# A change to a kernel

A Trainium2 kernel in Tile for eight cores. Each change is traced through the code before it is run; then its result is given, and at the end why.

## The inputs

From the reference program:

~~~python
D_MODEL = 1024
BATCH = 1
SEQ = 2048
DEPTH = 2
PLE_DIM = 256
RET_HEADS = 4
RET_HEAD_DIM = 128
SB_HEADS = 4
SB_HEAD_DIM = 128
RET_WIDTH = RET_HEADS * RET_HEAD_DIM
SB_WIDTH = SB_HEADS * SB_HEAD_DIM
EVEN_WIDTH = RET_WIDTH + SB_WIDTH
EVEN_PROJ = 4 * RET_WIDTH + 4 * SB_WIDTH
RET_CHUNK = 128
SB_BLOCK = 128
ROPE_BASE = 10000.0
RWKV_HEAD_DIM = 64
RWKV_HEADS = D_MODEL // RWKV_HEAD_DIM
DECAY_LORA = 64
ICLR_LORA = 64
VRES_LORA = 32
N_EVEN = (DEPTH + 1) // 2
N_ODD = DEPTH // 2
N_VRES = max(N_ODD - 1, 0)
RMS_EPS = 1e-6
GN_EPS = 1e-5
LNX_EPS = 64e-5
kernel_name = "hybrid_retention_stickbreak_rwkv7_ple"
_drawn_inputs = setup_float32
def setup_float32(seed: int = 0) -> dict:
    key = jax.random.key(0)
    ks = jax.random.split(key, 32)
    nrm = lambda kk, shape, s: jax.random.normal(kk, shape, jnp.float32) * s
    uni = lambda kk, shape: jax.random.uniform(kk, shape, jnp.float32)
    D = D_MODEL
    return {
        "x": nrm(ks[0], (BATCH, SEQ, D), 1.0),
        "p": nrm(ks[1], (DEPTH, BATCH, SEQ, PLE_DIM), 1.0),
        "norm_gain": 1.0 + nrm(ks[2], (DEPTH, D), 0.1),
        "final_gain": 1.0 + nrm(ks[3], (D,), 0.1),
        "ple_proj": nrm(ks[4], (DEPTH, PLE_DIM, D), PLE_DIM ** -0.5),
        "ple_gate": nrm(ks[5], (DEPTH, D, D), D ** -0.5),
        "even_w_in": nrm(ks[6], (N_EVEN, D, EVEN_PROJ), D ** -0.5),
        "even_w_out": nrm(ks[7], (N_EVEN, EVEN_WIDTH, D), EVEN_WIDTH ** -0.5),
        "ret_gn_gain": 1.0 + nrm(ks[8], (N_EVEN, RET_WIDTH), 0.1),
        "odd_mu": uni(ks[9], (N_ODD, 6, D)),
        "odd_w_in": nrm(ks[10], (N_ODD, 4, D, D), D ** -0.5),
        "odd_w_out": nrm(ks[11], (N_ODD, D, D), D ** -0.5),
        "rwkv_w0": -6.0 + 5.0 * uni(ks[12], (N_ODD, D)),
        "rwkv_w1": nrm(ks[13], (N_ODD, D, DECAY_LORA), D ** -0.5),
        "rwkv_w2": nrm(ks[14], (N_ODD, DECAY_LORA, D), 0.1 * DECAY_LORA ** -0.5),
        "rwkv_a0": nrm(ks[15], (N_ODD, D), 0.1),
        "rwkv_a1": nrm(ks[16], (N_ODD, D, ICLR_LORA), D ** -0.5),
        "rwkv_a2": nrm(ks[17], (N_ODD, ICLR_LORA, D), 0.1 * ICLR_LORA ** -0.5),
        "rwkv_v0": 1.0 + nrm(ks[18], (N_VRES, D), 0.1),
        "rwkv_v1": nrm(ks[19], (N_VRES, D, VRES_LORA), D ** -0.5),
        "rwkv_v2": nrm(ks[20], (N_VRES, VRES_LORA, D), 0.1 * VRES_LORA ** -0.5),
        "rwkv_k_k": 0.85 + nrm(ks[21], (N_ODD, D), 0.1),
        "rwkv_k_a": 1.0 + nrm(ks[22], (N_ODD, D), 0.1),
        "rwkv_r_k": nrm(ks[23], (N_ODD, RWKV_HEADS, RWKV_HEAD_DIM), 0.1),
        "rwkv_lnx_gain": 1.0 + nrm(ks[24], (N_ODD, D), 0.1),
        "rwkv_lnx_bias": nrm(ks[25], (N_ODD, D), 0.02),
    }
def setup_float32(seed=0):
    import zlib
    import numpy as np
    out = dict(_drawn_inputs(seed))
    spreads = {}
    factors = {'rwkv_w1': 8.0,
     'rwkv_w2': 8.0,
     'rwkv_a0': 3.966,
     'rwkv_a1': 3.974,
     'rwkv_a2': 4.009,
     'rwkv_lnx_bias': 8.0}
    for name, (base, spread) in spreads.items():
        noise = np.random.default_rng([zlib.crc32(name.encode()), seed]).standard_normal(out[name].shape)
        drawn = base * np.exp(spread * noise) if base else spread * noise
        out[name] = __import__('jax').numpy.asarray(drawn.astype(out[name].dtype))
    for name, factor in factors.items():
        out[name] = (out[name] * factor).astype(out[name].dtype)
    return out
def setup_inputs():
    return {k: jnp.asarray(v).astype(jnp.bfloat16) for k, v in setup_float32(0).items()}
~~~

## The kernel

This version passes the check below. Parts that the changes do not touch are left out, as marked.

~~~python
import numpy as np
import concourse.bass as bass
from concourse import mybir
from contextlib import ExitStack
from concourse.libnrt import PhysicalAddress, get_dma_mask_from_physical, logical_to_physical_core_id
BF = mybir.dt.bfloat16
F32 = mybir.dt.float32
AF = mybir.ActivationFunctionType
OP = mybir.AluOpType
PSUM = bass.MemoryType.PSUM
G8 = [list(range(8))]
def input_shard_spec():
    return {
        "ret_gn_gain": (None, ("core_a", "core_b")),
        "rwkv_lnx_gain": (None, ("core_a", "core_b", "hbm")),
    }
def _core_consts():
    out = np.zeros((8, 128, 900), np.float64)
    half = 64
    inv = (np.float32(10000.0) ** (-np.arange(half, dtype=np.float32) / np.float32(half))).astype(np.float32)
    ar = np.arange(128)
    for c in range(8):
# ... lines 23 to 46 left out
def _shared_consts():
    P = 128
# ... lines 49 to 71 left out
    def lvl(b):
        return ((tt // (2 * b) == ss // (2 * b)) & ((tt // b) % 2 == 1) & ((ss // b) % 2 == 0)).astype(float)
# ... lines 74 to 78 left out
def kernel(tc, ins, outs):
    nc = tc.nc
    V, A, Pl, T = nc.vector, nc.scalar, nc.gpsimd, nc.tensor
# ... lines 82 to 85 left out
    es = ExitStack()
    def flat(ap, s):
        return ap.rearrange(s)
    with es:
# ... lines 90 to 92 left out
        def open_pool(stack, name, bufs=1):
            return stack.enter_context(tc.tile_pool(name=name, bufs=bufs, reuse_waits="tile"))
# ... lines 95 to 102 left out
        sc = cst.tile([128, 1664], BF, name="sc")
        nc.scalar.dma_start(out=sc[:, 0:128], in_=sc_dram[:, 0:128])
        vr0 = act.tile([2, 1024], BF, name="vr0")
        nc.scalar.dma_start(out=vr0[:], in_=ins["norm_gain"][:, :])
        xn = act.tile([128, 3, 1024], BF, name="xn", tag="xn")
# ... lines 108 to 113 left out
        vr = act.tile([16, 1024], BF, name="vr")
        V.memset(vr[:], 0.0)
        Pl.dma_start(out=vr[2:8, :], in_=ins["odd_mu"][0, :, :])
        for r, nm in ((8, "rwkv_w0"), (9, "rwkv_a0"), (10, "rwkv_k_k"), (11, "rwkv_k_a"), (13, "rwkv_lnx_bias")):
            Pl.dma_start(out=vr[r:r + 1, :], in_=ins[nm][:, :])
        Pl.dma_start(out=vr[12:13, :], in_=ins["rwkv_r_k"][:, :, :].rearrange("a h n -> a (h n)"))
        Pl.dma_start(out=vr[14:15, 0:128], in_=ins["ret_gn_gain"][:, :])
        nc.scalar.dma_start(out=vr[15:16, 0:128], in_=ins["rwkv_lnx_gain"][:, :])
        def load_w(src, tag, n, bufs, eng, pool=None):
            t = (pool or wp).tile([128, 8, n], BF, name=tag, tag=tag, bufs=bufs)
            eng.dma_start(out=t[:], in_=src.rearrange("(k p) f -> p k f", p=128))
            return t
        win = ins["even_w_in"]
        W = {}
        cc = cst.tile([128, 1028], F32, name="cc")
        pn = act.tile([128, 2, 2, 256], BF, name="pn")
        pnh = act.tile([1, 256], BF, name="pnh")
        def load0(q):
            W[q] = load_w(win[0, :, 512 * q:512 * q + 512], "wb", 512, 6, nc.sync)
# ... lines 133 to 140 left out
        def load_ple(l):
            t = wp.tile([128, 2, 1024], BF, name=f"wple{l}", tag=f"wple{l}")
            nc.sync.dma_start(out=t[:], in_=ins["ple_proj"][l].rearrange("(k p) f -> p k f", p=128))
            wple.append(t)
# ... lines 145 to 152 left out
        maskB = sc[:, 1024:1152]
        I64 = sc[:, 1152:1216]
        nm1 = sc[:, 1216:1280]
        sg1T = sc[:, 1280:1344]
        sgl = [sc[:, 1344 + 64 * k:1408 + 64 * k] for k in range(5)]
        epsr = cst.tile([128, 4], F32, name="epsr")
# ... lines 159 to 163 left out
        p2 = pl0.enter_context(tc.tile_pool(name="p2", bufs=3, space=PSUM))
        p1 = pl0.enter_context(tc.tile_pool(name="p1", bufs=2, space=PSUM))
        def ps2(dt=F32):
            return p2.tile([128, 1024 if dt == F32 else 2048], dt, name="ps2", tag="ps2")
        def ps1(dt=F32):
            return p1.tile([128, 512 if dt == F32 else 1024], dt, name="ps1", tag="ps1")
        ss0 = cst.tile([128, 4], F32, name="ss0x")
        V.memset(ss0[:], 1024.0)
        sqx = act.tile([128, 3, 1024], BF, name="sqx", tag="sB")
# ... lines 173 to 180 left out
        vt0 = cst.tile([128, 8, 2], F32, name="vt0")
# ... lines 182 to 185 left out
        hn = a0.tile([128, 8, 258], BF, name="hn", tag="hn")
# ... lines 187 to 197 left out
        def halo_hn():
            V.tensor_tensor(hn[:, :, 256:257], ph[:, 0:8].unsqueeze(2), vt0[:, :, 0:1], op=OP.mult)
        xT = a0.tile([128, 8, 258], BF, name="xT")
        def raw_xT():
            pt = ps2(BF)
            ptv = pt[:].rearrange("p (k t) -> p k t", k=8)
            for k in range(8):
                for t in range(2):
                    T.transpose(ptv[:, k, 128 * t:128 * t + 128], xn[:, t, 128 * k:128 * k + 128], ident)
            A.copy(xT[:, :, 0:256], ptv)
            ph = ps1()
            for k in range(8):
                T.matmul(ph[:, k:k + 1], lhsT=xn[0:1, 2, 128 * k:128 * k + 128], rhs=sc[0:1, 0:1], start=True, stop=True)
            V.tensor_copy(xT[:, :, 256:257], ph[:, 0:8].unsqueeze(2))
        vt = cst.tile([128, 8, 16], F32, name="vt")
        def make_vt():
            pv = ps1(BF)
            for k in range(8):
                T.transpose(pv[:, 16 * k:16 * k + 16], vr[:, 128 * k:128 * k + 128], sc[0:16, 0:16])
            V.tensor_copy(vt[:], pv[:, 0:128].rearrange("p (k v) -> p k v", k=8))
        sA = act.tile([128, 8, 896], BF, name="sA", tag="sA")
        rA = a0.tile([128, 8, 896], BF, name="rA", tag="rA")
        sB = act.tile([128, 8, 640], BF, name="sB", tag="sB")
        rB = a0.tile([128, 8, 640], BF, name="rB", tag="rB")
        def exchange(dst, src):
            with tc.collective(replica_groups=G8, shared_outs=[dst[:]], sems=1) as c:
                (r,) = c.sems
                n = c.remote_dma_broadcast_einops(dst[:], src[:], remote_sem=r, rearrange="R p S f -> S p R f")
                c.wait_inc(r, n, acquire=[dst[:]])
        def nat(q):
            ps = ps2()
            for t in range(2):
                for k in range(8):
                    T.matmul(ps[:, 512 * t:512 * t + 512], lhsT=hn[:, k, 128 * t:128 * t + 128], rhs=W[q][:, k, :], start=(k == 0), stop=(k == 7))
            return ps
        def rope(ps, name):
            o = act.tile([128, 2, 4, 128], BF, name=name, tag="qk")
            t1 = act.tile([128, 2, 4, 128], BF, name="t1", tag="t1")
            t2 = act.tile([128, 2, 4, 128], BF, name="t2", tag="t2")
# ... lines 237 to 246 left out
        def head_tr(src):
            ps = ps1(BF)
            for h in range(4):
                for t in range(2):
                    T.transpose(ps[:, 256 * h + 128 * t:256 * h + 128 * t + 128], src[:, t, h, :], ident)
            return ps
        def dup(buf, o, n):
            bv = buf[:].rearrange("p (h d) f -> p h d f", d=2)
            V.tensor_copy(bv[:, :, 1, o:o + n], bv[:, :, 0, o:o + n])
        def d0(buf, o, n):
            return buf[:].rearrange("p (h d) f -> p h d f", d=2)[:, :, 0, o:o + n]
# ... lines 258 to 273 left out
        def projT(q, w, evac):
            ps = ps2()
            for h in range(4):
                for k in range(8):
                    T.matmul(ps[:, 256 * h:256 * h + 256], lhsT=W[q][:, k, 128 * h:128 * h + 128], rhs=hn[:, k, 0:256], start=(k == 0), stop=(k == 7))
            return ps
# ... lines 280 to 288 left out
        fence = cst.tile([1, 8], BF, name="fence")
# ... lines 290 to 296 left out
        sg0 = a0.tile([128, 8, 258], BF, name="sg0", tag="sg0")
        def gate0(qi, hh):
            q = (3, 7)[qi]
            ps = ps2()
            psv = ps[:].rearrange("p (a f) -> p a f", a=2)
            for a in range(2):
                h = 2 * hh + a
                for k in range(8):
                    T.matmul(psv[:, a, 0:257], lhsT=W[q][:, k, 128 * h:128 * h + 128], rhs=hn[:, k, 0:257], start=(k == 0), stop=(k == 7))
            f = 4 * qi + 2 * hh
            A.activation(sg0[:, f:f + 2, 0:257], psv[:, :, 0:257], AF.Sigmoid)
            V.tensor_tensor(sg0[:, f:f + 2, 0:257], psv[:, :, 0:257], sg0[:, f:f + 2, 0:257], op=OP.mult)
# ... lines 309 to 314 left out
        pT = act0.tile([128, 2, 2, 258], BF, name="pT")
# ... lines 316 to 326 left out
        sR = a0.tile([128, 8, 130], BF, name="sR")
        rR = a0.tile([128, 8, 130], BF, name="rR")
        sS = a0.tile([128, 8, 130], BF, name="sS")
        rS = a0.tile([128, 8, 130], BF, name="rS")
        V.memset(sR[:], 0.0)
        mneg = act.tile([128, 256], BF, name="mneg")
        V.tensor_copy(mneg[:], cc[:, 640:896])
        V.memset(sS[:], 0.0)
        kd = act.tile([128, 8, 2, 128], BF, name="kd")
        for t in range(2):
            V.tensor_scalar(kd[:, :, t, :], rA[:, :, 384 + 128 * t:512 + 128 * t], cc[:, 896 + t:897 + t], None, op0=OP.mult)
        sm = act.tile([128, 8, 2, 128], BF, name="sm", tag="sm")
# ... lines 339 to 350 left out
        Sf = act.tile([128, 7, 128], F32, name="Sf")
# ... lines 352 to 357 left out
        Sb = act.tile([128, 7, 128], BF, name="Sb")
        A.copy(Sb[:], Sf[:])
        qd = act.tile([128, 8, 128], BF, name="qd", tag="qd")
# ... lines 361 to 370 left out
        zero = act.tile([128, 512], BF, name="zero")
# ... lines 372 to 375 left out
        R = [[act.tile([128, 512], BF, name=f"R{h}{v}") for v in range(2)] for h in range(2)]
# ... lines 377 to 382 left out
        def dims(k):
            J, hf = tasks[k]
            i0 = max(J, 4 * hf)
            return J, hf, i0, 4 * hf + 4, (4 * hf + 4 - i0) * 128, (i0 - 4 * hf) * 128
        def s_z(k):
            J, hf, i0, i1, n, c0 = dims(k)
            z = ps2()
            zv = z[:].rearrange("p (b q) -> p b q", b=2)
            for b in (1, 0):
                T.matmul(zv[:, b, 0:n], lhsT=rB[:, J, 128 + 128 * b:256 + 128 * b], rhs=rB[:, i0:i1, 0:128], start=True, stop=False, skip_group_check=True)
                if i0 == J:
                    T.matmul(zv[:, b, 0:128], lhsT=ident, rhs=mneg[:, 128 * b:128 * b + 128], start=False, stop=False, skip_group_check=True)
            st[k] = [zv, None, None, None]
        def s_min(k):
            n = dims(k)[4]
            e1 = sb.tile([128, 2, 512], F32, name="e1", tag="e1")
            V.tensor_scalar(e1[:, :, 0:n], st[k][0][:, :, 0:n], 40.0, None, op0=OP.min)
            st[k][1] = e1
        def s_ln(k):
            n = dims(k)[4]
            e1 = st[k][1]
            A.activation(e1[:, :, 0:n], e1[:, :, 0:n], AF.Exp)
            A.activation(e1[:, :, 0:n], e1[:, :, 0:n], AF.Ln, bias=1.0)
        def s_max(k):
            n = dims(k)[4]
            sp = sb.tile([128, 2, 512], BF, name="sp", tag="sp", bufs=3)
            V.tensor_tensor(sp[:, :, 0:n], st[k][1][:, :, 0:n], st[k][0][:, :, 0:n], op=OP.max)
            st[k][2] = sp
        def s_mm2(k):
            J, hf, i0, i1, n, c0 = dims(k)
            zv, sp = st[k][0], st[k][2]
            for b in (1, 0):
                T.matmul(zv[:, b, 0:n], lhsT=nL, rhs=sp[:, b, 0:n], start=False, stop=False, skip_group_check=True)
                if b == 0:
                    T.matmul(zv[:, b, 0:n], lhsT=nones, rhs=sp[:, 1, 0:n], start=False, stop=False, skip_group_check=True)
            for b in (1, 0):
                T.matmul(zv[:, b, 0:n], lhsT=nones, rhs=R[hf][ver[hf]][:, c0:c0 + n], start=False, stop=True, skip_group_check=True)
        def s_R(k):
            J, hf, i0, i1, n, c0 = dims(k)
            sp = st[k][2]
            if J > 0:
                old, new = R[hf][ver[hf]], R[hf][1 - ver[hf]]
                V.tensor_tensor(new[:, c0:c0 + n], old[:, c0:c0 + n], sp[:, 1, 0:n], op=OP.add)
                V.tensor_tensor(new[:, c0:c0 + n], new[:, c0:c0 + n], sp[:, 0, 0:n], op=OP.add)
                ver[hf] = 1 - ver[hf]
        def s_w(k):
            n = dims(k)[4]
            w = sb.tile([128, 2, 512], BF, name="w", tag="w")
            A.activation(w[:, :, 0:n], st[k][0][:, :, 0:n], AF.Exp)
            st[k][3] = w
        def s_av(k):
            J, hf, i0, i1, n, c0 = dims(k)
            w = st[k][3]
            for b in (1, 0):
                T.matmul(oacc[hf][:, c0:c0 + n], lhsT=rB[:, J, 384 + 128 * b:512 + 128 * b], rhs=w[:, b, 0:n], start=False, stop=(J == 0 and b == 0), skip_group_check=True)
            del st[k]
        W1 = {}
        owin = ins["odd_w_in"]
        def load1(q, hf):
            W1[q, hf] = load_w(owin[0, q, :, 512 * hf:512 * hf + 512], "wb", 512, 6, nc.sync)
        lw1 = wp.tile([128, 8, 128], BF, name="lw1")
        nc.sync.dma_start(out=lw1[:, :, 0:64], in_=ins["rwkv_w1"][0].rearrange("(k p) f -> p k f", p=128))
        nc.sync.dma_start(out=lw1[:, :, 64:128], in_=ins["rwkv_a1"][0].rearrange("(k p) f -> p k f", p=128))
        lw2 = wp.tile([64, 2, 1024], BF, name="lw2")
# ... lines 447 to 450 left out
        o16 = act.tile([128, 1024], BF, name="o16", tag="o16")
# ... lines 452 to 458 left out
        od = act.tile([128, 1024], BF, name="od")
        V.tensor_tensor(od[:], o16[:], pm[:], op=OP.subtract)
        osq = act.tile([128, 1024], BF, name="osq", tag="o16")
# ... lines 462 to 468 left out
        orl = act.tile([128, 1024], F32, name="orl", tag="sm")
        A.activation(orl[:], pvv[:], AF.Ln, bias=epsr[:, 0:1])
        orr = act.tile([128, 1024], BF, name="orr", tag="qd")
        A.activation(orr[:], orl[:], AF.Exp, scale=-0.5)
        NT = len(tasks)
# ... lines 474 to 498 left out
        mx = act.tile([128, 8, 258], BF, name="mx", tag="mx")
        def mix(kind, r2):
            rv2 = r2[:].rearrange("p (h q) f -> p h q f", q=2)
            for pp in range(2):
                V.tensor_tensor(mx[:, 4 * kind:4 * kind + 4, 128 * pp:128 * pp + 128], rv2[:, :, pp, 0:128], sg0[:, 4 * kind:4 * kind + 4, 128 * pp:128 * pp + 128], op=OP.mult)
            V.tensor_tensor(mx[:, 4 * kind:4 * kind + 4, 256:257], rv2[:, :, 1, 128:129], sg0[:, 4 * kind:4 * kind + 4, 256:257], op=OP.mult)
        h1p = act.tile([128, 8, 258], F32, name="h1p", tag="h1p")
        h1b = act.tile([128, 8, 258], BF, name="h1b", tag="h1b")
        ple = act.tile([128, 8, 258], BF, name="ple", tag="ple")
        def pairT(w, rhs, ks, wd, f):
            ps = ps2()
            psv = ps[:].rearrange("p (a f) -> p a f", a=2)
            for a in range(2):
                for n, k in enumerate(ks):
                    T.matmul(psv[:, a, 0:wd], lhsT=w[:, k, 128 * (f + a):128 * (f + a) + 128], rhs=rhs(k), start=(n == 0), stop=(n == len(ks) - 1))
            return psv
# ... lines 515 to 526 left out
        fgb = cst.tile([128, 1024], BF, name="fgb")
# ... lines 528 to 531 left out
        sgg = act.tile([128, 8, 258], BF, name="sgg", tag="sgg")
        h2 = act0.tile([128, 8, 258], BF, name="h2", tag="h2")
        sq1 = act.tile([128, 8, 258], BF, name="sq", tag="sq")
        hn1 = act0.tile([128, 8, 258], BF, name="hn1", tag="hn1")
# ... lines 536 to 546 left out
        ms = act0.tile([128, 260], F32, name="ms", tag="ms")
        A.preload_act_table_set("natural_log_exp_and_others")
        A.activation(ms[:, 0:257], pss[:, 0:257], AF.Ln, scale=1.0 / 1024, bias=epsr[:, 3:4])
        rstd = act0.tile([128, 260], BF, name="rstd", tag="rstd")
# ... lines 551 to 560 left out
        xx = act.tile([128, 8, 256], BF, name="xx")
        V.tensor_tensor(xx[:, :, 1:256], hn1[:, :, 0:255], hn1[:, :, 1:256], op=OP.subtract)
        V.tensor_tensor(xx[:, :, 0:1], hn1[:, :, 256:257], hn1[:, :, 0:1], op=OP.subtract)
        def lerp_scale(pi, on_act):
            xs = act.tile([128, 8, 256], BF, name="xs", tag="xs", bufs=2)
            for k in range(8):
                if on_act:
                    A.mul(xs[:, k, :], xx[:, k, :], vt[:, k, 2 + pi:3 + pi])
                else:
                    V.tensor_scalar(xs[:, k, :], xx[:, k, :], vt[:, k, 2 + pi:3 + pi], None, op0=OP.mult)
            return xs
        def lerp_add(xs):
            V.tensor_tensor(xs[:], xs[:], hn1[:, :, 0:256], op=OP.add)
            return xs
        def lerp(pi):
            return lerp_add(lerp_scale(pi, False))
        big = {}
        def buf(nm, dt=BF, tag=None, pool=None):
            t = (pool or act).tile([128, 8, 256], dt, name=nm, tag=tag or nm)
            big[nm] = t
            return t
# ... lines 582 to 585 left out
        def proj1(xs, q):
            r = []
            for hf in range(2):
                ps = ps2()
                for a in range(4):
                    for k in range(8):
                        T.matmul(ps[:, 256 * a:256 * a + 256], lhsT=W1[q, hf][:, k, 128 * a:128 * a + 128], rhs=xs[:, k, :], start=(k == 0), stop=(k == 7))
                yield hf, ps
        def lora_up(i, src, dst):
            for f in range(0, 8, 4):
                ps = ps2()
                for a in range(4):
                    T.matmul(ps[:, 256 * a:256 * a + 256], lhsT=lw2[:, i, 128 * (f + a):128 * (f + a) + 128], rhs=src[:], start=True, stop=True)
                for a in range(4):
                    A.activation(dst[:, f + a, :], ps[:, 256 * a:256 * a + 256], AF.Sigmoid, bias=vt[:, f + a, 8 + i:9 + i])
        omka = cst.tile([128, 8], F32, name="omka")
        V.tensor_scalar(omka[:], vt[:, :, 11], -1.0, 1.0, op0=OP.mult, op1=OP.add)
        ple1 = act0.tile([128, 2, 1032], BF, name="ple1")
# ... lines 604 to 609 left out
        rsm = act.tile([128, 2048], BF, name="rsm", tag="ksm")
# ... lines 611 to 617 left out
        tw = act.tile([64, 256], BF, name="tw")
# ... lines 619 to 627 left out
        ta = act.tile([64, 256], BF, name="ta")
# ... lines 629 to 638 left out
        sC = act.tile([128, 8, 1296], BF, name="sC")
        rC = a1s.tile([128, 8, 1296], BF, name="rC")
        scf = act.tile([128, 8, 8], F32, name="scf")
# ... lines 642 to 646 left out
        f1 = act.tile([128, 3, 8, 256], BF, name="f1", tag="f1")
# ... lines 648 to 661 left out
        V.tensor_tensor(ksq, kkT, kkT, op=OP.mult)
        pbs = []
        for hf in range(2):
# ... lines 665 to 667 left out
            ksm = act.tile([128, 1024], F32, name="ksm", tag="ksm", bufs=1)
# ... lines 669 to 678 left out
        vT = act.tile([128, 8, 512], BF, name="vT", tag="F1")[:, :, 0:256]
        for hf, ps in proj1(xv, 2):
            A.copy(hv(vT, hf), p4(ps))
        V.tensor_tensor(kkT, kkT, rkn, op=OP.mult)
# ... lines 683 to 687 left out
        xg = act.tile([128, 8, 256], BF, name="xs", tag="xs", bufs=2)
# ... lines 689 to 726 left out
        act = a1s
        pl1 = ExitStack()
        p2 = pl1.enter_context(tc.tile_pool(name="q2", bufs=3, space=PSUM))
        p1 = pl1.enter_context(tc.tile_pool(name="q1", bufs=2, space=PSUM))
        l1c = ExitStack()
        sc2 = open_pool(l1c, "sc2", 3)
        rcf = act.tile([128, 8, 8], F32, name="rcf")
        V.tensor_tensor(rcf[:], rC[:, :, 1280:1288], rC[:, :, 1288:1296], op=OP.add)
        dcy = act.tile([128, 33], F32, name="dcy")
        grf = act.tile([128, 33], F32, name="grf")
        V.memset(grf[:], 0.0)
        V.tensor_copy(grf[:, 0:32].rearrange("p (r n) -> p r n", r=8), rcf[:, :, 4:8])
        V.tensor_tensor(dcy[:, 0:32].rearrange("p (r n) -> p r n", r=8), rcf[:, :, 0:4], grf[:, 1:33].rearrange("p (r n) -> p r n", r=8), op=OP.add)
        A.activation(dcy[:, 0:32], dcy[:, 0:32], AF.Exp, scale=-cdec)
        s4 = wm.tile([128, 8, 256], BF, name="s4")
        r4 = wm.tile([128, 8, 256], BF, name="r4")
        Sst = act.tile([128, 33, 64], BF, name="Sst")
        V.memset(Sst[:, 0, :], 0.0)
        def mk(nm, w, dt=BF, bufs=4):
            return sc2.tile([128, w], dt, name=nm, tag=nm, bufs=bufs)
        b8 = lambda m, w: m.unsqueeze(1).broadcast_to([128, 8, w])
        hj = lambda h, j: 4 * h + j
        q8 = lambda t: t[:].rearrange("p (q t) -> p q t", q=8)
        cj = lambda t: t[:].rearrange("p (c j f) -> p c j f", c=2, j=4)
        qs = [(h, j, c) for j in range(4) for h in range(2) for c in range(2)]
        def group(g):
            def rv(h, j, off, lo, n):
                return rC[64 * h:64 * h + 64, 2 * g + j // 2, off + 128 * (j % 2) + lo:off + 128 * (j % 2) + lo + n]
            def vn(c, j, h):
                o = 1024 + 128 * (j % 2) + 64 * h
                return rC[64 * c:64 * c + 64, 2 * g + j // 2, o:o + 64]
            def kr2(h, j, c):
                o = 128 * (j % 2) + 64 * c
                return rC[64 * h:64 * h + 64, 2 * g + j // 2, 0:512].rearrange("p (a t) -> p a t", a=2)[:, :, o:o + 64]
# ... lines 761 to 764 left out
            AM = mk("AM", 1024)
            AMv = AM[:].rearrange("p (q a t) -> p q a t", q=8, a=2)
            V.tensor_tensor(AM[:].rearrange("p (q f) -> p q f", q=8), psA[:].rearrange("p (q f) -> p q f", q=8), b8(maskA, 128), op=OP.mult)
            IAT = mk("IAT", 512)
            V.tensor_tensor(q8(IAT), AMv[:, :, 0, :], b8(I64, 64), op=OP.add)
            yield 0.5, 1.5, 0
            psC = ps2()
            for (h, j, c) in qs:
                o = 512 * h + 64 * j
                T.matmul(psC[64 * c:64 * c + 64, o:o + 64], lhsT=rv(h, j, 0, 64 * c, 64), rhs=rv(h, j, 512, 64 * c, 64), start=True, stop=True)
            TX = mk("TX", 1024, bufs=5)
            TXv = TX[:].rearrange("p (a q t) -> p a q t", a=2, q=8)
            t0 = mk("Xs", 512)
            V.tensor_tensor(t0[:].rearrange("p (h j t) -> p h j t", h=2, j=4), psC[:].rearrange("p (h j t) -> p h j t", h=2, j=8)[:, :, 0:4, :], nm1.unsqueeze(1).unsqueeze(1).broadcast_to([128, 2, 4, 64]), op=OP.mult)
            V.tensor_tensor(TXv[:, 0], q8(t0), b8(I64, 64), op=OP.add)
            V.tensor_tensor(TXv[:, 1], q8(IAT), b8(sg1T, 64), op=OP.mult)
            yield 0.3, 1.3, 0
            for li in range(5):
                px = ps1()
                for (h, j, c) in qs:
                    q = hj(h, j)
                    T.matmul(px[64 * c:64 * c + 64, 64 * q:64 * q + 64], lhsT=IAT[64 * c:64 * c + 64, 64 * q:64 * q + 64], rhs=TX[64 * c:64 * c + 64, 64 * q:64 * q + 64], start=True, stop=True)
                Xs = mk("Xs", 512)
                V.tensor_tensor(q8(Xs), q8(px), b8(sgl[li], 64), op=OP.mult)
                yield 0.45, 0.65, 0
                if li == 1:
                    psB = ps2()
                    for (h, j, c) in qs:
                        o = 512 * h + 128 * j
                        T.matmul(psB[64 * c:64 * c + 64, o:o + 128].rearrange("p (a t) -> p a t", a=2), lhsT=rv(h, j, 768, 64 * c, 64), rhs=kr2(h, j, c), start=True, stop=True)
                if li == 0:
                    ptr = ps2(BF)
                    for ti, off in enumerate((0, 512, 768)):
# ... lines 798 to 801 left out
                pt2 = ps2()
                for (h, j, c) in qs:
                    q = hj(h, j)
                    rr = slice(64 * c, 64 * c + 64)
                    if li < 4:
                        T.matmul(pt2[rr, 64 * q:64 * q + 64], lhsT=TX[rr, 512 + 64 * q:576 + 64 * q], rhs=Xs[rr, 64 * q:64 * q + 64], start=True, stop=True)
                    T.matmul(pt2[rr, 512 + 64 * q:576 + 64 * q], lhsT=Xs[rr, 64 * q:64 * q + 64], rhs=TX[rr, 512 + 64 * q:576 + 64 * q], start=True, stop=True)
                TX = mk("TX", 1024, bufs=5)
                if li < 4:
                    A.copy(TX[:], pt2[:])
                else:
                    A.copy(TX[:, 512:1024], pt2[:, 512:1024])
                if li == 1:
                    BR = mk("WU", 1024)
                    A.copy(BR[:], psB[:])
                    BM = mk("BM", 1024)
                    Pl.tensor_tensor(BM[:].rearrange("p (q f) -> p q f", q=8), BR[:].rearrange("p (q f) -> p q f", q=8), b8(maskB, 128), op=OP.mult)
                    yield 1.4, 0, 1.9
                elif li == 0:
                    RHS = mk("RHS", 1024)
# ... lines 822 to 825 left out
                    A.mul(nb[:], ptr[:, 512:1024], -1.0)
                    A.copy(kn[:], ptr[:, 1024:1536])
                    yield 2.2, 0, 2.7
                else:
                    yield 0.9, 0, 0.95
            pz = ps1()
            for (h, j, c) in qs:
                q = hj(h, j)
                rr = slice(64 * c, 64 * c + 64)
                T.matmul(pz[rr, 64 * q:64 * q + 64], lhsT=BM[rr, 128 * q:128 * q + 64], rhs=vn(c, j, h), start=True, stop=True)
            A.copy(RHS[:].rearrange("p (q a f) -> p q a f", q=8, a=2)[:, :, 1, :], q8(pz))
            yield 0.45, 0, 0.55
            pw2 = ps2()
            for (h, j, c) in qs:
                q = hj(h, j)
                rr = slice(64 * c, 64 * c + 64)
                T.matmul(pw2[rr, 128 * q:128 * q + 128], lhsT=TX[rr, 512 + 64 * q:576 + 64 * q], rhs=RHS[rr, 128 * q:128 * q + 128], start=True, stop=True)
            WU = mk("WU", 1024)
            A.copy(WU[:], pw2[:])
            yield 0.9, 0, 0.95
            pp = ps2()
            pq2 = ps2()
            rr = lambda c: slice(64 * c, 64 * c + 64)
            for (h, j, c) in qs:
                q = hj(h, j)
                T.matmul(pp[rr(h), 512 * c + 64 * j:512 * c + 64 * j + 64], lhsT=WU[rr(c), 128 * q:128 * q + 64], rhs=nb[rr(c), 128 * j + 64 * h:128 * j + 64 * h + 64], start=True, stop=True)
            for (h, j, c) in qs:
                q = hj(h, j)
                T.matmul(pp[rr(h), 512 * c + 256 + 64 * j:512 * c + 64 * j + 320], lhsT=WU[rr(c), 128 * q:128 * q + 64], rhs=AM[rr(c), 128 * q + 64:128 * q + 128], start=True, stop=True)
            for (h, j, c) in qs:
                q = hj(h, j)
                o = 512 * c + 64 * j
                T.matmul(pq2[rr(h), o:o + 64], lhsT=kn[rr(c), 128 * j + 64 * h:128 * j + 64 * h + 64], rhs=vn(c, j, h), start=True, stop=False)
                T.matmul(pq2[rr(h), o:o + 64], lhsT=nb[rr(c), 128 * j + 64 * h:128 * j + 64 * h + 64], rhs=WU[rr(c), 128 * q + 64:128 * q + 128], start=False, stop=True)
            for (h, j, c) in qs:
                q = hj(h, j)
                o = 512 * c + 256 + 64 * j
                T.matmul(pq2[rr(h), o:o + 64], lhsT=vn(c, j, h), rhs=BM[rr(c), 128 * q + 64:128 * q + 128], start=True, stop=False)
                T.matmul(pq2[rr(h), o:o + 64], lhsT=WU[rr(c), 128 * q + 64:128 * q + 128], rhs=AM[rr(c), 128 * q + 64:128 * q + 128], start=False, stop=True)
            PT = mk("PT", 512, bufs=4)
            pqv = pq2[:].rearrange("p (c a j f) -> p c a j f", c=2, a=2, j=4)
            YI = mk("YI", 512, bufs=4)
            A.copy(cj(YI), pqv[:, :, 1])
            ppv = pp[:].rearrange("p (c a j f) -> p c a j f", c=2, a=2, j=4)
            V.tensor_tensor(cj(PT), ppv[:, :, 0], I64.unsqueeze(1).unsqueeze(1).broadcast_to([128, 2, 4, 64]), op=OP.add)
            R2 = mk("R2", 512, bufs=4)
            rtv = rC[:, 2 * g:2 * g + 2, 256:512].rearrange("p r (j c f) -> p r j c f", j=2, c=2)
            QD = mk("QD", 512)
            dv = dcy[:, 8 * g:8 * g + 8].rearrange("p (j c) -> p c j", c=2).unsqueeze(3).broadcast_to([128, 2, 4, 64])
            V.tensor_tensor(cj(QD), pqv[:, :, 0], dv, op=OP.mult)
            for c in range(2):
                V.tensor_tensor(cj(R2)[:, c].rearrange("p (r j) f -> p r j f", r=2), ppv[:, c, 1].rearrange("p (r j) f -> p r j f", r=2), rtv[:, :, :, c, :], op=OP.add)
            passed.add(g)
            yield 2.2, 2.0, 0.6
            while chained[0] < g:
                yield None
            for j in range(4):
                for c in range(2):
# ... lines 884 to 886 left out
                    for h in range(2):
                        T.matmul(pcn[rr(h), o:o + 64], lhsT=cj(PT)[rr(h), c, j, :], rhs=Sst[rr(h), n, :], start=True, stop=True)
                    V.scalar_tensor_tensor(Sst[:, n + 1, :], pcn[:, o:o + 64], dcy[:, n:n + 1], cj(QD)[:, c, j, :], op0=OP.mult, op1=OP.add)
                    if n == 8 * g + 7:
                        chained[0] = g + 1
                    yield 0.1, 0.15, 0
            py = ps1()
            for (h, j, c) in qs:
                q = hj(h, j)
                o = 256 * c + 64 * j
                T.matmul(py[rr(h), o:o + 64], lhsT=Sst[rr(h), 8 * g + 2 * j + c, :], rhs=cj(R2)[rr(h), c, j, :], start=True, stop=True)
            y16 = mk("y16", 512, bufs=1)
            V.tensor_tensor(y16[:], py[:], YI[:], op=OP.add)
            yield 0.5, 0.65, 0
            pmn = ps1()
            T.matmul(pmn[:], lhsT=bones64, rhs=y16[:], start=True, stop=True)
            yd = mk("yd", 512, bufs=1)
            V.tensor_tensor(yd[:], y16[:], pmn[:], op=OP.subtract)
            ysq = mk("ysq", 512, bufs=1)
            V.tensor_tensor(ysq[:], yd[:], yd[:], op=OP.mult)
            yield 0.4, 1.1, 0
            pvr = ps1()
            T.matmul(pvr[:], lhsT=bones64, rhs=ysq[:], start=True, stop=True)
            yr = mk("yr", 512, F32, 1)
            A.activation(yr[:], pvr[:], AF.Ln, bias=epsr[:, 1:2])
            A.activation(yr[:], yr[:], AF.Exp, scale=-0.5)
            yield 0.4, 0, 1.4
            for c in range(2):
                V.scalar_tensor_tensor(s4[:, 2 * g:2 * g + 2, :].rearrange("p r (j c f) -> p (r j) c f", j=2, c=2)[:, :, c, :], cj(yd)[:, c], vt[:, 0, 15:16], cj(yr)[:, c], op0=OP.mult, op1=OP.mult)
            yield 0, 1.1, 0
        chained = [0]
        passed = set()
        gens = [group(g) for g in range(4)]
        ready = {g: 3.0 * g for g in range(4)}
        blocked = set()
        tp = tv = ta_ = 0.0
        while ready:
            g = min((x for x in ready if x not in blocked), key=lambda x: (max(ready[x], tp), x))
            was = chained[0]
            try:
                cost = next(gens[g])
            except StopIteration:
                del ready[g]
                continue
            if cost is None:
                blocked.add(g)
                continue
            st0 = max(tp, ready[g])
            tp = st0 + cost[0]
            fin = [tp]
            if cost[1]:
                tv = max(tv, tp + 0.2) + cost[1]
                fin.append(tv)
            if cost[2]:
                ta_ = max(ta_, tp + 0.2) + cost[2]
                fin.append(ta_)
            ready[g] = max(fin) + 0.2
            print('MODEL', g, round(st0,1), [round(x,2) for x in cost], round(ready[g],1))
            if chained[0] != was:
                for b in blocked:
                    ready[b] = max(ready[b], ready[g])
                blocked = set()
# ... lines 949 to 956 left out
        zz = act.tile([128, 128], BF, name="zz")
# ... lines 958 to 967 left out
        fo = act.tile([128, 2, 1024], BF, name="fo")
        fall = act.tile([128, 8, 1024], BF, name="fall0")
        fall1 = act.tile([128, 8, 1024], BF, name="fall1")
        A.preload_act_table_set("sigmoid_and_others")
        ss = act.tile([128, 4], F32, name="ssf")
        Pl.memset(fall[:, 1:8, :], 0.0)
        Pl.memset(fall1[:, 1:8, :], 0.0)
        nhalf = act.tile([128, 1], F32, name="nhalf")
# ... lines 976 to 980 left out
        for t in range(2):
# ... lines 982 to 988 left out
            gt = act.tile([128, 1024], BF, name=f"gt{t}", tag=f"gt{t}")
            A.activation(gt[:], pg[:], AF.Sigmoid)
            V.tensor_tensor(gt[:], ple1[:, t, 0:1024], gt[:], op=OP.mult)
            h4 = act.tile([128, 1024], BF, name=f"h4{t}", tag=f"h4{t}")
# ... lines 993 to 1020 left out
~~~

## The check

Each version is built for the chip and then run in the instruction-level simulator with its race detector on. The run must end, and the outputs must be finite and agree with the reference within bounds. A version can fail by a data race, a semaphore race, a deadlock, NaN or inf, wrong values, a read of memory that it has not written, or a refusal by the build. The simulator fills memory that was never written with NaN and refuses most reads of bytes that still belong to an earlier tile. Tile gives a tile its slot at its first write; tiles of one tag take their slots in the order in which the code first writes them, while other ready work may be reordered; a deadlock over slots is found when the kernel is built.

## Change 1, to the kernel above

~~~diff
--- before.py
+++ after.py
@@ -9,6 +9,7 @@
 OP = mybir.AluOpType
 PSUM = bass.MemoryType.PSUM
 G8 = [list(range(8))]
+STEPS = "002011000120101201301102300202130210212311010021030320102030101031321210213213013121223232031232212323331333333232321233"
 def input_shard_spec():
     return {
         "ret_gn_gain": (None, ("core_a", "core_b")),
@@ -726,8 +727,8 @@
         wgate1 = [load_w(ins["ple_gate"][1, :, 512 * a:512 * a + 512], "wb", 512, 6, nc.sync) for a in range(2)]
         act = a1s
         pl1 = ExitStack()
-        p2 = pl1.enter_context(tc.tile_pool(name="q2", bufs=3, space=PSUM))
-        p1 = pl1.enter_context(tc.tile_pool(name="q1", bufs=2, space=PSUM))
+        p2 = pl1.enter_context(tc.tile_pool(name="q2", bufs=2, space=PSUM))
+        p1 = pl1.enter_context(tc.tile_pool(name="q1", bufs=4, space=PSUM))
         l1c = ExitStack()
         sc2 = open_pool(l1c, "sc2", 3)
         rcf = act.tile([128, 8, 8], F32, name="rcf")
@@ -738,6 +739,9 @@
         V.tensor_copy(grf[:, 0:32].rearrange("p (r n) -> p r n", r=8), rcf[:, :, 4:8])
         V.tensor_tensor(dcy[:, 0:32].rearrange("p (r n) -> p r n", r=8), rcf[:, :, 0:4], grf[:, 1:33].rearrange("p (r n) -> p r n", r=8), op=OP.add)
         A.activation(dcy[:, 0:32], dcy[:, 0:32], AF.Exp, scale=-cdec)
+        XL = [sc2.tile([128, 512], BF, name=f"XL{i}", bufs=1) for i in range(5)]
+        for x_ in XL:
+            Pl.tensor_copy(x_[:].rearrange("p (q t) -> p q t", q=8), I64.unsqueeze(1).broadcast_to([128, 8, 64]))
         s4 = wm.tile([128, 8, 256], BF, name="s4")
         r4 = wm.tile([128, 8, 256], BF, name="r4")
         Sst = act.tile([128, 33, 64], BF, name="Sst")
@@ -749,6 +753,7 @@
         q8 = lambda t: t[:].rearrange("p (q t) -> p q t", q=8)
         cj = lambda t: t[:].rearrange("p (c j f) -> p c j f", c=2, j=4)
         qs = [(h, j, c) for j in range(4) for h in range(2) for c in range(2)]
+        rr = lambda c: slice(64 * c, 64 * c + 64)
         def group(g):
             def rv(h, j, off, lo, n):
                 return rC[64 * h:64 * h + 64, 2 * g + j // 2, off + 128 * (j % 2) + lo:off + 128 * (j % 2) + lo + n]
@@ -767,31 +772,38 @@
             V.tensor_tensor(AM[:].rearrange("p (q f) -> p q f", q=8), psA[:].rearrange("p (q f) -> p q f", q=8), b8(maskA, 128), op=OP.mult)
             IAT = mk("IAT", 512)
             V.tensor_tensor(q8(IAT), AMv[:, :, 0, :], b8(I64, 64), op=OP.add)
-            yield 0.5, 1.5, 0
+            yield
             psC = ps2()
             for (h, j, c) in qs:
                 o = 512 * h + 64 * j
                 T.matmul(psC[64 * c:64 * c + 64, o:o + 64], lhsT=rv(h, j, 0, 64 * c, 64), rhs=rv(h, j, 512, 64 * c, 64), start=True, stop=True)
-            TX = mk("TX", 1024, bufs=5)
+            TX = mk("TX", 1024)
             TXv = TX[:].rearrange("p (a q t) -> p a q t", a=2, q=8)
-            t0 = mk("Xs", 512)
+            t0 = mk("t0", 512, bufs=1)
             V.tensor_tensor(t0[:].rearrange("p (h j t) -> p h j t", h=2, j=4), psC[:].rearrange("p (h j t) -> p h j t", h=2, j=8)[:, :, 0:4, :], nm1.unsqueeze(1).unsqueeze(1).broadcast_to([128, 2, 4, 64]), op=OP.mult)
             V.tensor_tensor(TXv[:, 0], q8(t0), b8(I64, 64), op=OP.add)
             V.tensor_tensor(TXv[:, 1], q8(IAT), b8(sg1T, 64), op=OP.mult)
-            yield 0.3, 1.3, 0
+            yield
             for li in range(5):
+                b = 2 << li
+                half = lambda ap, w: ap.rearrange("p (n w b) -> p n w b", w=2, b=b)[:, :, w, :]
+                X = XL[li]
                 px = ps1()
                 for (h, j, c) in qs:
                     q = hj(h, j)
-                    T.matmul(px[64 * c:64 * c + 64, 64 * q:64 * q + 64], lhsT=IAT[64 * c:64 * c + 64, 64 * q:64 * q + 64], rhs=TX[64 * c:64 * c + 64, 64 * q:64 * q + 64], start=True, stop=True)
-                Xs = mk("Xs", 512)
-                V.tensor_tensor(q8(Xs), q8(px), b8(sgl[li], 64), op=OP.mult)
-                yield 0.45, 0.65, 0
-                if li == 1:
-                    psB = ps2()
-                    for (h, j, c) in qs:
-                        o = 512 * h + 128 * j
-                        T.matmul(psB[64 * c:64 * c + 64, o:o + 128].rearrange("p (a t) -> p a t", a=2), lhsT=rv(h, j, 768, 64 * c, 64), rhs=kr2(h, j, c), start=True, stop=True)
+                    T.matmul(px[rr(c), 32 * q:32 * q + 32].rearrange("p (n b) -> p n b", b=b), lhsT=IAT[rr(c), 64 * q:64 * q + 64], rhs=half(TX[rr(c), 64 * q:64 * q + 64], 0), start=True, stop=True)
+                V.tensor_tensor(half(X[:], 0).rearrange("p (q n) b -> p q n b", q=8), px[:, 0:256].rearrange("p (q n b) -> p q n b", q=8, b=b), half(sgl[li], 0).unsqueeze(1).broadcast_to([128, 8, 32 // b, b]), op=OP.mult)
+                yield
+                pt2 = ps1()
+                for (h, j, c) in qs:
+                    q = hj(h, j)
+                    if li < 4:
+                        T.matmul(pt2[rr(c), 32 * q:32 * q + 32].rearrange("p (n b) -> p n b", b=b), lhsT=TX[rr(c), 512 + 64 * q:576 + 64 * q], rhs=half(X[rr(c), 64 * q:64 * q + 64], 0), start=True, stop=True)
+                    T.matmul(pt2[rr(c), 256 + 32 * q:288 + 32 * q].rearrange("p (n b) -> p n b", b=b), lhsT=X[rr(c), 64 * q:64 * q + 64], rhs=half(TX[rr(c), 512 + 64 * q:576 + 64 * q], 1), start=True, stop=True)
+                if li < 4:
+                    A.copy(half(TX[:, 0:512], 0), pt2[:, 0:256].rearrange("p (n b) -> p n b", b=b))
+                A.copy(half(TX[:, 512:1024], 1), pt2[:, 256:512].rearrange("p (n b) -> p n b", b=b))
+                yield
                 if li == 0:
                     ptr = ps2(BF)
                     for ti, off in enumerate((0, 512, 768)):
@@ -799,25 +811,6 @@
                             o = 512 * ti + 128 * j
                             src = rC[:, 2 * g + j // 2, off + 128 * (j % 2):off + 128 * (j % 2) + 128]
                             T.transpose(ptr[:, o:o + 128], src, ident)
-                pt2 = ps2()
-                for (h, j, c) in qs:
-                    q = hj(h, j)
-                    rr = slice(64 * c, 64 * c + 64)
-                    if li < 4:
-                        T.matmul(pt2[rr, 64 * q:64 * q + 64], lhsT=TX[rr, 512 + 64 * q:576 + 64 * q], rhs=Xs[rr, 64 * q:64 * q + 64], start=True, stop=True)
-                    T.matmul(pt2[rr, 512 + 64 * q:576 + 64 * q], lhsT=Xs[rr, 64 * q:64 * q + 64], rhs=TX[rr, 512 + 64 * q:576 + 64 * q], start=True, stop=True)
-                TX = mk("TX", 1024, bufs=5)
-                if li < 4:
-                    A.copy(TX[:], pt2[:])
-                else:
-                    A.copy(TX[:, 512:1024], pt2[:, 512:1024])
-                if li == 1:
-                    BR = mk("WU", 1024)
-                    A.copy(BR[:], psB[:])
-                    BM = mk("BM", 1024)
-                    Pl.tensor_tensor(BM[:].rearrange("p (q f) -> p q f", q=8), BR[:].rearrange("p (q f) -> p q f", q=8), b8(maskB, 128), op=OP.mult)
-                    yield 1.4, 0, 1.9
-                elif li == 0:
                     RHS = mk("RHS", 1024)
                     RHv = RHS[:].rearrange("p (h j a f) -> p h j a f", h=2, j=4, a=2)
                     nb = mk("nb", 512)
@@ -825,60 +818,64 @@
                     A.copy(RHv[:, :, :, 0, :], ptr[:, 0:512].rearrange("p (j h f) -> p h j f", j=4, h=2))
                     A.mul(nb[:], ptr[:, 512:1024], -1.0)
                     A.copy(kn[:], ptr[:, 1024:1536])
-                    yield 2.2, 0, 2.7
-                else:
-                    yield 0.9, 0, 0.95
-            pz = ps1()
-            for (h, j, c) in qs:
-                q = hj(h, j)
-                rr = slice(64 * c, 64 * c + 64)
-                T.matmul(pz[rr, 64 * q:64 * q + 64], lhsT=BM[rr, 128 * q:128 * q + 64], rhs=vn(c, j, h), start=True, stop=True)
-            A.copy(RHS[:].rearrange("p (q a f) -> p q a f", q=8, a=2)[:, :, 1, :], q8(pz))
-            yield 0.45, 0, 0.55
+                    yield
+                if li == 1:
+                    psB = ps2()
+                    for (h, j, c) in qs:
+                        o = 512 * h + 128 * j
+                        T.matmul(psB[64 * c:64 * c + 64, o:o + 128].rearrange("p (a t) -> p a t", a=2), lhsT=rv(h, j, 768, 64 * c, 64), rhs=kr2(h, j, c), start=True, stop=True)
+                    BR = mk("WU", 1024)
+                    A.copy(BR[:], psB[:])
+                    BM = mk("BM", 1024)
+                    Pl.tensor_tensor(BM[:].rearrange("p (q f) -> p q f", q=8), BR[:].rearrange("p (q f) -> p q f", q=8), b8(maskB, 128), op=OP.mult)
+                    yield
+                if li == 3:
+                    pz = ps1()
+                    for (h, j, c) in qs:
+                        q = hj(h, j)
+                        T.matmul(pz[rr(c), 64 * q:64 * q + 64], lhsT=BM[rr(c), 128 * q:128 * q + 64], rhs=vn(c, j, h), start=True, stop=True)
+                    A.copy(RHS[:].rearrange("p (q a f) -> p q a f", q=8, a=2)[:, :, 1, :], q8(pz))
+                    yield
             pw2 = ps2()
             for (h, j, c) in qs:
                 q = hj(h, j)
-                rr = slice(64 * c, 64 * c + 64)
-                T.matmul(pw2[rr, 128 * q:128 * q + 128], lhsT=TX[rr, 512 + 64 * q:576 + 64 * q], rhs=RHS[rr, 128 * q:128 * q + 128], start=True, stop=True)
+                T.matmul(pw2[rr(c), 128 * q:128 * q + 128], lhsT=TX[rr(c), 512 + 64 * q:576 + 64 * q], rhs=RHS[rr(c), 128 * q:128 * q + 128], start=True, stop=True)
             WU = mk("WU", 1024)
             A.copy(WU[:], pw2[:])
-            yield 0.9, 0, 0.95
+            yield
             pp = ps2()
             pq2 = ps2()
-            rr = lambda c: slice(64 * c, 64 * c + 64)
             for (h, j, c) in qs:
                 q = hj(h, j)
                 T.matmul(pp[rr(h), 512 * c + 64 * j:512 * c + 64 * j + 64], lhsT=WU[rr(c), 128 * q:128 * q + 64], rhs=nb[rr(c), 128 * j + 64 * h:128 * j + 64 * h + 64], start=True, stop=True)
             for (h, j, c) in qs:
                 q = hj(h, j)
-                T.matmul(pp[rr(h), 512 * c + 256 + 64 * j:512 * c + 64 * j + 320], lhsT=WU[rr(c), 128 * q:128 * q + 64], rhs=AM[rr(c), 128 * q + 64:128 * q + 128], start=True, stop=True)
-            for (h, j, c) in qs:
-                q = hj(h, j)
                 o = 512 * c + 64 * j
                 T.matmul(pq2[rr(h), o:o + 64], lhsT=kn[rr(c), 128 * j + 64 * h:128 * j + 64 * h + 64], rhs=vn(c, j, h), start=True, stop=False)
                 T.matmul(pq2[rr(h), o:o + 64], lhsT=nb[rr(c), 128 * j + 64 * h:128 * j + 64 * h + 64], rhs=WU[rr(c), 128 * q + 64:128 * q + 128], start=False, stop=True)
+            PT = mk("PT", 512)
+            ppv = pp[:].rearrange("p (c a j f) -> p c a j f", c=2, a=2, j=4)
+            pqv = pq2[:].rearrange("p (c a j f) -> p c a j f", c=2, a=2, j=4)
+            V.tensor_tensor(cj(PT), ppv[:, :, 0], I64.unsqueeze(1).unsqueeze(1).broadcast_to([128, 2, 4, 64]), op=OP.add)
+            QD = mk("QD", 512)
+            dv = dcy[:, 8 * g:8 * g + 8].rearrange("p (j c) -> p c j", c=2).unsqueeze(3).broadcast_to([128, 2, 4, 64])
+            V.tensor_tensor(cj(QD), pqv[:, :, 0], dv, op=OP.mult)
+            yield
+            for (h, j, c) in qs:
+                q = hj(h, j)
+                T.matmul(pp[rr(h), 512 * c + 256 + 64 * j:512 * c + 64 * j + 320], lhsT=WU[rr(c), 128 * q:128 * q + 64], rhs=AM[rr(c), 128 * q + 64:128 * q + 128], start=True, stop=True)
             for (h, j, c) in qs:
                 q = hj(h, j)
                 o = 512 * c + 256 + 64 * j
                 T.matmul(pq2[rr(h), o:o + 64], lhsT=vn(c, j, h), rhs=BM[rr(c), 128 * q + 64:128 * q + 128], start=True, stop=False)
                 T.matmul(pq2[rr(h), o:o + 64], lhsT=WU[rr(c), 128 * q + 64:128 * q + 128], rhs=AM[rr(c), 128 * q + 64:128 * q + 128], start=False, stop=True)
-            PT = mk("PT", 512, bufs=4)
-            pqv = pq2[:].rearrange("p (c a j f) -> p c a j f", c=2, a=2, j=4)
-            YI = mk("YI", 512, bufs=4)
-            A.copy(cj(YI), pqv[:, :, 1])
-            ppv = pp[:].rearrange("p (c a j f) -> p c a j f", c=2, a=2, j=4)
-            V.tensor_tensor(cj(PT), ppv[:, :, 0], I64.unsqueeze(1).unsqueeze(1).broadcast_to([128, 2, 4, 64]), op=OP.add)
-            R2 = mk("R2", 512, bufs=4)
+            R2 = mk("R2", 512)
             rtv = rC[:, 2 * g:2 * g + 2, 256:512].rearrange("p r (j c f) -> p r j c f", j=2, c=2)
-            QD = mk("QD", 512)
-            dv = dcy[:, 8 * g:8 * g + 8].rearrange("p (j c) -> p c j", c=2).unsqueeze(3).broadcast_to([128, 2, 4, 64])
-            V.tensor_tensor(cj(QD), pqv[:, :, 0], dv, op=OP.mult)
             for c in range(2):
                 V.tensor_tensor(cj(R2)[:, c].rearrange("p (r j) f -> p r j f", r=2), ppv[:, c, 1].rearrange("p (r j) f -> p r j f", r=2), rtv[:, :, :, c, :], op=OP.add)
-            passed.add(g)
-            yield 2.2, 2.0, 0.6
-            while chained[0] < g:
-                yield None
+            YI = mk("YI", 512)
+            A.copy(cj(YI), pqv[:, :, 1])
+            yield
             for j in range(4):
                 for c in range(2):
                     pcn = ps1()
@@ -887,9 +884,7 @@
                     for h in range(2):
                         T.matmul(pcn[rr(h), o:o + 64], lhsT=cj(PT)[rr(h), c, j, :], rhs=Sst[rr(h), n, :], start=True, stop=True)
                     V.scalar_tensor_tensor(Sst[:, n + 1, :], pcn[:, o:o + 64], dcy[:, n:n + 1], cj(QD)[:, c, j, :], op0=OP.mult, op1=OP.add)
-                    if n == 8 * g + 7:
-                        chained[0] = g + 1
-                    yield 0.1, 0.15, 0
+                    yield
             py = ps1()
             for (h, j, c) in qs:
                 q = hj(h, j)
@@ -897,55 +892,26 @@
                 T.matmul(py[rr(h), o:o + 64], lhsT=Sst[rr(h), 8 * g + 2 * j + c, :], rhs=cj(R2)[rr(h), c, j, :], start=True, stop=True)
             y16 = mk("y16", 512, bufs=1)
             V.tensor_tensor(y16[:], py[:], YI[:], op=OP.add)
-            yield 0.5, 0.65, 0
+            yield
             pmn = ps1()
             T.matmul(pmn[:], lhsT=bones64, rhs=y16[:], start=True, stop=True)
             yd = mk("yd", 512, bufs=1)
             V.tensor_tensor(yd[:], y16[:], pmn[:], op=OP.subtract)
             ysq = mk("ysq", 512, bufs=1)
             V.tensor_tensor(ysq[:], yd[:], yd[:], op=OP.mult)
-            yield 0.4, 1.1, 0
+            yield
             pvr = ps1()
             T.matmul(pvr[:], lhsT=bones64, rhs=ysq[:], start=True, stop=True)
             yr = mk("yr", 512, F32, 1)
             A.activation(yr[:], pvr[:], AF.Ln, bias=epsr[:, 1:2])
             A.activation(yr[:], yr[:], AF.Exp, scale=-0.5)
-            yield 0.4, 0, 1.4
+            yield
             for c in range(2):
                 V.scalar_tensor_tensor(s4[:, 2 * g:2 * g + 2, :].rearrange("p r (j c f) -> p (r j) c f", j=2, c=2)[:, :, c, :], cj(yd)[:, c], vt[:, 0, 15:16], cj(yr)[:, c], op0=OP.mult, op1=OP.mult)
-            yield 0, 1.1, 0
-        chained = [0]
-        passed = set()
+            yield
         gens = [group(g) for g in range(4)]
-        ready = {g: 3.0 * g for g in range(4)}
-        blocked = set()
-        tp = tv = ta_ = 0.0
-        while ready:
-            g = min((x for x in ready if x not in blocked), key=lambda x: (max(ready[x], tp), x))
-            was = chained[0]
-            try:
-                cost = next(gens[g])
-            except StopIteration:
-                del ready[g]
-                continue
-            if cost is None:
-                blocked.add(g)
-                continue
-            st0 = max(tp, ready[g])
-            tp = st0 + cost[0]
-            fin = [tp]
-            if cost[1]:
-                tv = max(tv, tp + 0.2) + cost[1]
-                fin.append(tv)
-            if cost[2]:
-                ta_ = max(ta_, tp + 0.2) + cost[2]
-                fin.append(ta_)
-            ready[g] = max(fin) + 0.2
-            print('MODEL', g, round(st0,1), [round(x,2) for x in cost], round(ready[g],1))
-            if chained[0] != was:
-                for b in blocked:
-                    ready[b] = max(ready[b], ready[g])
-                blocked = set()
+        for x in STEPS:
+            next(gens[int(x)])
         exchange(r4, s4)
         l1c.close()
         act = open_pool(l1b, "fin")
~~~

### Trace

1. Hunks in order.
 - `STEPS` added: a fixed resume order for the four generators.
 - `q2` goes from 3 to 2 bufs and `q1` from 2 to 4.
 - Five tiles `XL0..XL4` [128,512] BF, filled by `Pl.tensor_copy` from `I64`.
 - `rr` moves outside `group`.
 - `TX` becomes one tile per group updated in place, and `t0` gets its own tag with one buf.
 - The level loop computes half the columns only, in `ps1` tiles.
 - ptr and psB become separate steps, and the pz step moves into the level loop at li = 3. The matmuls into `pp`/`pq2` are split over two steps.
 - The `chained`/`passed` waiting and the cost model go.

2. PSUM size. A `ps2` tile is 4 KiB, two banks; a `ps1` tile is one bank. 2×2 + 4×1 = 8 banks, exactly the eight the Trainium skill's PSUM page gives; before it was 3×2 + 2 = 8. `px` uses 256 fp32 and `pt2` 512, each within one bank.

3. SBUF in `sc2`. TX loses one 2 KiB buf; Xs loses 4×1 KiB; t0 adds 1 KiB; XL adds 5×1 KiB. Net change is 0 bytes.

4. Do the XL tiles share a slot? They carry no tag, but have distinct names. `R` is built the same way, `name=f"R{h}{v}"` without a tag, and its four tiles are live together with old and new both in use, so names give distinct slots.

5. Does `STEPS` resume each generator the right number of times? Yields per group: 1 (AM), 2 (psC), then li0: 3 px, 4 pt2, 5 ptr; li1: 6, 7, 8 psB; li2: 9, 10; li3: 11, 12, 13 pz; li4: 14, 15; 16 pw2; 17 pp/pq2; 18 R2/YI; 19–26 chain; 27 py; 28 yd; 29 yr; 30 s4. That is 30. In tens the string is 0020110001, 2010120130, 1102300202, 1302102123, 1101002103, 0320102030, 1010313212, 1021321301, 3121223232, 0312322123, 2333133333, 3232321233: 120 characters. Zeros 6+4+4+2+4+5+2+2+0+1 = 30; ones 3+3+2+3+4+1+4+4+2+2+1+1 = 30; twos 1+2+3+3+1+2+2+2+5+4+1+4 = 30; threes 0+1+1+2+1+2+2+2+3+3+8+5 = 30. Every s4 write is traced and no StopIteration arises.

6. With `while chained[0] < g` gone, is Sst read before its writer is traced? Group g's first chain step is resume 19 and needs group g-1's resume 26. The 26th 0 is at position 62 and the 19th 1 at 66. The 26th 1 is at 84 and the 19th 2 at 86. The 26th 2 is at 101 and the 19th 3 at 103. Each predecessor comes first, so `Sst[:, n, :]` always has a traced writer.

7. XL[li] is shared by all groups. Can another group overwrite it between V's write (resumes 3, 6, 9, 11, 14) and the pt2 matmuls (4, 7, 10, 12, 15)? Positions by group 0, 1, 2, 3:
 - li0: 4–7, 10–13, 16–24, 32–40.
 - li1: 9–12, 18–21, 30–34, 52–59.
 - li2: 17–20, 31–35, 39–47, 67–75.
 - li3: 23–26, 38–41, 53–57, 78–81.
 - li4: 29–33, 44–48, 70–73, 89–92.

 No two intervals of one level overlap, and the write-after-read from group to group is a tracked tile dependency. Values survive.

8. Are half updates the same arithmetic? The old step was X = (IATᵀ T) masked by sgl, T ← T·X, Tᵀ ← Xᵀ·Tᵀ. psC puts the `rv(h, j, 0, ...)` index on partitions; T is lower triangular and at level b block diagonal. `lvl` couples tt in an odd block with ss in an even block, so the off-diagonal part of X sits in even-block columns. Odd columns of X are identity columns: px has unit diagonal there, and sgl must keep the diagonal or the old product would have lost T. XL starts as identity, and only `half(X[:], 0)` is written. T·X leaves odd columns alone; hence `half(TX[:, 0:512], 0)`. Even rows of T·X equal even rows of T, since T's even row touches only its own block, where X has identity rows. Those rows are columns of Tᵀ, so updating `half(..., 1)` suffices. Parts of `_shared_consts` are left out; the sgl contents are inferred only as far as the passing version requires.

9. Index arithmetic. li = 0: b = 2, 64 columns split into 16 blocks of (2,2); the half has 32 columns, stored at 32q. li = 2: b = 8, 4 blocks. li = 4: b = 32, one block. `px[:, 0:256]` is (q n b) = 8·(32/b)·b. The copy back views 256 as (n b) with n = 256/b, and TX's half has 512/(2b) = 256/b blocks: equal, in the same order. At li = 4 the first 256 columns of pt2 are neither written nor read. All 32·8 columns on both partition halves of px are written before V reads them.

10. Operand legality. V reads px (PSUM) and sgl (SBUF): one PSUM input. Patterns have three free dims, as `rtv[:, :, :, c, :]` has with strides that do not merge. Pl reads and writes SBUF only. TensorE writes PSUM only; c = 0 and c = 1 land on partitions 0–63 and 64–127, so different row tiles touch different quadrants in px and pt2.

11. Accumulation. Each px/pt2 matmul is start and stop alone, so clearing bits elsewhere in the bank loses nothing. In pq2 each start=True is followed at once by its start=False onto the same columns. The PSUM page says start clears bits, not data, so columns finished in resume 17 stay readable while resume 18 writes the other half; V's reads and those matmuls share a bank and are ordered by Tile.

12. Slots of `ps2`. pp and pq2 hold both slots over resumes 17–18. What lies between? Group 0: 43 to 45, with 44 = group 1 resume 14 (px). Group 1: 61 to 63, with 62 = group 0 resume 26. Group 2: 83 to 85, with 84 = group 1 resume 26. Group 3: 100 to 102, with 101 = group 2 resume 26. All use `ps1`; no `ps2` demand falls inside.

13. One-buf tags. yd: group 0's last read at 91 precedes group 1's yd at 98. But group 2 writes yd at 114 and yr at 116, ahead of group 1's last read at 117; group 3 writes y16 at 113, ahead of group 2's read at 114. Is that a cycle? The read at 117 needs yd and yr of group 1, ready from 105, and depends on nothing blocked, so it may go first. Then yd2 and ysq2 run, y16_2 frees, y16_3 runs, pmn3 is written, then pvr2, yr2, the s4 write of group 2, and only then yd3, ysq3, pvr3, yr3. The `ps1` order py2, py3, pmn2, pmn3, pvr2, pvr3 agrees, with four slots. Progress exists, relying on V's ready work passing a blocked first write.

14. Remaining tags. WU order is BR0@14, BR1@22, WU0@36, BR2@37, WU1@55, BR3@65, WU2@76, WU3@95; each reused slot's last reader (BM, or resume 18) is traced earlier. AM, IAT, TX, RHS, nb, kn, BM, PT, QD, R2 and YI have four bufs for four groups. BM (resume 8) precedes pz (13), and RHS is complete before pw2 (16).

15. Forecast. No certain fault was found. The riskiest new access is the shared `X = XL[li]`, closed by the disjoint intervals of step 7. The residual risks are the one-buf tail of step 13 and the unseen sgl table. The version is expected to build, finish and agree.

Verdict before the run: it passes the check (chance of passing: 86 in 100).

### Result

The version deadlocked.

~~~text
concourse.bass_interp.DeadlockException: Deadlock detected!
Tile y16_3924 (needed by I-3925, InstTensorTensor from kernel.py::894) is waiting for a slot of tag 'y16' (without tag= or offset=, a tile's tag is its name) of pool 'sc2' (bufs=1); all of that tag's slots are held by y16_3905.
If the tiles on a line above must be live at the same time, raise bufs= for their tag or give some of them another tag.
Core 0, ins I-3929, InstTensorTensor from kernel.py::899 deadlocked waiting for instruction I-3925, InstTensorTensor from kernel.py::894 to start in instruction I-3929
Core 0, ins I-3931, InstTensorTensor from kernel.py::901 deadlocked waiting for instruction I-3929, InstTensorTensor from kernel.py::899 to complete in instruction I-3931
Core 0, ins I-3933, InstMatmult from kernel.py::897 deadlocked waiting for instruction I-3925, InstTensorTensor from kernel.py::894 to complete in instruction I-3933
Core 0, ins I-3935, InstTensorTensor from kernel.py::899 deadlocked waiting for instruction I-3925, InstTensorTensor from kernel.py::894 to complete in instruction I-3935
Core 0, ins I-3935, InstTensorTensor from kernel.py::899 deadlocked waiting for instruction I-3933, InstMatmult from kernel.py::897 to complete in instruction I-3935
Core 0, ins I-3935, InstTensorTensor from kernel.py::899 deadlocked waiting for instruction I-3929, InstTensorTensor from kernel.py::899 to start in instruction I-3935
Core 0, ins I-3935, InstTensorTensor from kernel.py::899 deadlocked waiting for instruction I-3931, InstTensorTensor from kernel.py::901 to start in instruction I-3935
Core 0, ins I-3937, InstTensorTensor from kernel.py::901 deadlocked waiting for instruction I-3935, InstTensorTensor from kernel.py::899 to complete in instruction I-3937
Core 0, ins I-3937, InstTensorTensor from kernel.py::901 deadlocked waiting for instruction I-3931, InstTensorTensor from kernel.py::901 to start in instruction I-3937
Core 0, ins I-3939, InstMatmult from kernels/tile_own_ff
~~~

## Trying a fix

Step 13 saw this order and wrongly let V pass the blocked write. I-3925 is group 3's `y16` write, resume 27 at position 113 of `STEPS`; its one slot is held by y16_3905, group 2's from 112. I-3929, group 2's `yd` at 114, reads that tile, yet the message has it waiting for I-3925 to start, which closes the cycle. `STEPS` set it off; the old cost model is gone. The cut rest of the message is not needed. The same inversion stands elsewhere: `yd` 2 at 114 and `yr` 2 at 116 precede group 1's last reads at 117; `yd` 3 and `ysq` 3 at 115 precede group 2's reads at 118 and 116. A repair by reordering must, to be safe, trace each holder's last reader before the next first write. More bufs would cost SBUF; reordering the tail costs none.

~~~diff
--- before.py
+++ after.py
@@ -10,5 +10,5 @@
 PSUM = bass.MemoryType.PSUM
 G8 = [list(range(8))]
-STEPS = "002011000120101201301102300202130210212311010021030320102030101031321210213213013121223232031232212323331333333232321233"
+STEPS = "002011000120101201301102300202130210212311010021030320102030101031321210213213013121223232031232212323331333333212322333"
 def input_shard_spec():
     return {
~~~

The tail is now group 2 resume 27, group 1's 30, group 2's 28, group 3's 27, group 2's 29 and 30, then group 3's 28 to 30. Every one-buf `y16`, `yd`, `ysq` and `yr` is last read before its next first write is traced. Counts stay 30 each, the chain order and `ps2` use lie earlier and are unchanged, and no space is added. What remains is a value or race fault in the half-column levels, hidden because the build stopped. Chance of passing: 86 in 100.

The patched version passed the check.

The run confirms that the new order of the tail clears the deadlock, and that the half-column levels, which no earlier run had reached, pass the check. The patch cures the fault for the check; it was not run on a chip. It gives up only some interleaving among the last tails. Moving `y16` alone was not tried, so the part that spaces `yd`, `yr` and `ysq` is not separately proven. For `ysq` the try's "must" is stricter than the fault needs: the last reader of group 2's `ysq`, at 116, is the matmul into `pvr` on `T`, which needs nothing that `V` writes from 115 on except group 2's own earlier tiles and, by way of the matmul before it, `y16` of group 3. That pair alone closes no cycle.

## Why change 1 failed

What decides the case is the order between two first writes on `V`. Group 3's `y16` write waits for the slot that group 2's `yd` must free by reading, and that `yd` write, itself the first write of its tile, waits for the `y16` write before it to start. The message prints both waits. It does not show whether a later reader that makes no first write would be held back too. The Trainium skill's PSUM page states that VectorE's queue is strict FIFO on the chip, but this deadlock arose earlier, while the build was ordering the instructions. Before the change, `chained` held each group's chain back, and by the printed costs eight chain steps of about 0.65 likely kept the tails apart.

On a chip. The build stops while the instructions are being ordered, so no program exists and nothing reaches a chip.

The trace in hindsight. Step 13 went wrong. It saw the place, "group 3 writes y16 at 113, ahead of group 2's read at 114", and dismissed it with "Progress exists, relying on V's ready work passing a blocked first write". That passing was assumed, not checked. The kernel stands in a `tc.manual_schedule()` region, where every engine issues its instructions in the order written, so the permission that other ready work may be reordered does not hold on `V`. The printed lines put the `y16` and `yd` writes both on `V`. The step's claim that the read at 117 "may go first" rests on the same assumption.

Step 6 asked only whether `Sst` had a traced writer after `chained` went, not what spacing of the tails that wait also gave. Step 15 named step 13 as a residual risk, yet ranked the shared `XL` above it; the patched version keeps `XL` and passes. The resume counts of step 5 and the positions in step 13 hold.

To carry over. When a fixed issue order replaces a scheduler or a wait, list for each tag every first write that must reuse a slot against the last reader of the tile that held it. If that reader comes later on the same engine, or depends on work that does, do not count on reordering to break the cycle where that engine's order is fixed, as it is in a `tc.manual_schedule()` region.
